# A change to a kernel

A Trainium2 kernel in raw Bass. Each change is traced through the code before it is run; then its result is given, and at the end why.

## The inputs

From the reference program:

~~~python
D_MODEL = 1024
BATCH = 1
SEQ = 512
DEPTH = 1
HEAD_DIM = 64
ATTN_GROUPS = ((128, 1), (512, 4), (2048, 16))
ATTN_HEADS_PER_GROUP = 4
ATTN_HEADS = ATTN_HEADS_PER_GROUP * len(ATTN_GROUPS)
ATTN_WIDTH = ATTN_HEADS * HEAD_DIM
ATTN_OUT_WIDTH = ATTN_HEADS_PER_GROUP * HEAD_DIM
ATTN_BLOCK = 128
ROPE_THETA = 500000.0
ROPE_DIM = HEAD_DIM // 4
RWKV_HEADS = D_MODEL // HEAD_DIM
RWKV_WIDTH = RWKV_HEADS * HEAD_DIM
DECAY_LORA = 64
ICLR_LORA = 64
GATE_LORA = 128
D_FF = 4 * D_MODEL
NORM_EPS = 1e-6
GN_EPS = 64e-5
NEG_INF = -1e30
SPLITS = (ATTN_WIDTH, ATTN_WIDTH, ATTN_WIDTH,
          RWKV_WIDTH, RWKV_WIDTH, RWKV_WIDTH,
          DECAY_LORA, ICLR_LORA, GATE_LORA,
          D_MODEL, D_MODEL)
ATTN_QKV_WIDTH = 3 * ATTN_WIDTH
SHIFT_WIDTH = 3 * RWKV_WIDTH + DECAY_LORA + ICLR_LORA + GATE_LORA
IN_WIDTH = sum(SPLITS)
DEPTH_2 = 2
PLE_DIM = 256
Q_BLOCK = 128
EPS = 1e-6
MLA_HEADS = 8
MLA_Q_RANK = 256
MLA_KV_RANK = 128
MLA_NOPE = 64
MLA_ROPE = 32
def setup_inputs(seed=0):
    out = dict(first_inputs(seed))
    for name, value in second_inputs(seed + 1).items():
        if name != "x":
            out[name + "_2"] = value
    return out
def setup_inputs(seed=0):
    import zlib
    import numpy as np
    out = dict(_drawn_inputs(seed))
    spreads = {}
    factors = {'norm_ffn_pre': 3.283,
     'iclr_a0': 5.085,
     'gn_w': 3.936,
     'gn_b': 5.45,
     'g_q_lora_2': 8.0,
     'g_kv_lora_2': 6.906,
     'g_mla_q_2': 8.0,
     'g_mla_k_2': 8.0,
     'g_diff_q_2': 4.142,
     'g_diff_k_2': 4.327,
     'lam_q1_2': 3.19,
     'lam_q2_2': 8.0,
     'lam_k2_2': 4.911,
     'g_win_q_2': 8.0,
     'g_win_k_2': 8.0,
     'conv_b_2': 4.649,
     'g_ple_in_2': 5.987}
    for name, (base, spread) in spreads.items():
        noise = np.random.default_rng([zlib.crc32(name.encode()), seed]).standard_normal(out[name].shape)
        drawn = base * np.exp(spread * noise) if base else spread * noise
        out[name] = jnp.asarray(drawn.astype(out[name].dtype))
    for name, factor in factors.items():
        out[name] = (out[name] * factor).astype(out[name].dtype)
    return out
~~~

## The kernel

This version passes the check below. Parts that the changes do not touch are left out, as marked.

~~~python
from contextlib import ExitStack
import numpy as np
import concourse.bass as bass
from concourse import mybir
F32 = mybir.dt.float32
F32R = mybir.dt.float32r
I32 = mybir.dt.int32
ALU = mybir.AluOpType
ACT = mybir.ActivationFunctionType
AX = mybir.AxisListType.X
P = 128
T = 512
NQ = T // P
D = 1024
KD = D // P
# ... lines 16 to 22 stand in the diff
AW = AH * HD
GH = 4
# ... lines 25 to 30 left out
MH, NOPE, ROPE, MV = 8, 64, 32, 64
MQ = NOPE + ROPE
QR, KVR = 256, 128
DH, DV = 4, 128
WH, WKV = 8, 2
BW = 512
# ... lines 37 to 44 stand in the diff
G_DIFF = (4, 2, 1, 1)
G_WIN = (3, 3, 1, 1)
# ... lines 47 to 54 left out
def tile_of(name, layer, row, col, rows=P, cols=P, at_row=0, at_col=0):
    return (name, layer, row, rows, col, cols, at_row, at_col)
def weight_plan():
    plan = []
    def mat(tag, name, layer, col, k=KD, row=0):
        for t in range(k):
            plan.append((tag, [tile_of(name, layer, row + t * P, col)]))
    def four(tag, tiles, k=KD):
        assert len(tiles) == 4
        for t in range(k):
            for name, layer, col in tiles:
                plan.append((tag, [tile_of(name, layer, t * P, col)]))
# ... lines 67 to 76 stand in the diff
    for t in range(KD):
        for n in range(4):
            plan.append(("v4", [tile_of("w_in", 0, t * P, 2 * AW + n * P)]))
# ... lines 80 to 87 stand in the diff
    for j in range(KD):
        plan.append(("w2", [tile_of("decay_w2", 0, 0, j * P, rows=LORA)]))
        plan.append(("a2", [tile_of("iclr_a2", 0, 0, j * P, rows=LORA, at_row=LORA)]))
# ... lines 91 to 114 left out
    for l in range(LAYERS):
# ... lines 116 to 120 left out
        c0 = QR + KVR + ROPE
# ... lines 122 to 125 left out
        for half in range(2):
# ... lines 127 to 138 left out
        def branch(b):
            for n in range(KD):
                for t in range(BW // P):
# ... lines 142 to 148 stand in the diff
        gate(1, 0, KD)
        branch(1)
# ... lines 151 to 186 left out
    at, n = {}, 0
    for name, cols in [("c", 8), ("ada_b", 48), ("norm_mix_pre", 8), ("norm_mix_post", 8), ("norm_ffn_pre", 8),
                       ("norm_ffn_post", 8), ("shift_mu", 26), ("decay_w0", 8), ("iclr_a0", 8), ("k_k", 8),
                       ("k_a", 8), ("r_k", 8), ("gn_w", 8), ("gn_b", 8)]:
        at[name] = n
        n += cols
    for name, cols in [("g_mix_2", 8), ("g_q_lora_2", 2), ("g_kv_lora_2", 1), ("g_mla_q_2", 1), ("g_mla_k_2", 1),
                       ("g_diff_q_2", 1), ("g_diff_k_2", 1), ("lam_q1_2", 1), ("lam_k1_2", 1), ("lam_q2_2", 1),
                       ("lam_k2_2", 1), ("g_diff_out_2", 1), ("g_win_q_2", 1), ("g_win_k_2", 1), ("win_sink_2", 8),
                       ("g_ffn_2", 8), ("conv_w_2", 66), ("conv_b_2", 22), ("g_ple_2", 8), ("g_ple_in_2", 8)]:
# ... lines 197 to 204 left out
M_NEAR, M_MOD4, M_MOD16, M_BAND, M_END = 0, 256, 768, 1280, 1664
# ... lines 206 to 208 left out
    row, col = i[:, None], i[None, :]
# ... lines 210 to 241 left out
    for at, d in ((M_MOD4, 4), (M_MOD16, 16)):
# ... lines 243 to 246 left out
class Signals:
    def __init__(self, nc, ctx):
        self.nc, self.ctx, self.of = nc, ctx, {}
    def __getitem__(self, name):
        if name not in self.of:
            self.of[name] = self.ctx.enter_context(self.nc.semaphore(name))
        return self.of[name]
class Counts:
    def __init__(self, eng, sem, step):
        self.eng, self.sem, self.last = eng, sem, step
        self.raised, self.seen = {}, {}
        self.turn = None
    def value(self, name, count):
        per = self.turn[1].get(name, 0) if self.turn else 0
        return count + self.turn[0] * per if per else count
    def up(self, name):
        self.raised[name] = self.raised.get(name, 0) + 1
        self.last = name
        return 1
    def own(self):
        return self.value(self.last, self.raised[self.last])
    def due(self, name, n=1):
        self.seen[name] = self.seen.get(name, 0) + n
        return self.value(name, self.seen[name])
# ... lines 271 to 274 left out
        self.counts, self.n, self.per = counts, n, per
# ... lines 276 to 293 left out
class Buffers:
    def __init__(self, nc, ctx, ncols, cols):
        def sb(name, shape, dt=F32):
            return ctx.enter_context(nc.sbuf_tensor(name, shape, dt))
        self.cols = cols
        self.raw = sb("raw", [P, RAW, TILES * P])
# ... lines 300 to 302 left out
        self.h_hi, self.h_lo = sb("h_hi", [P, KD, T], F32R), sb("h_lo", [P, KD, T], F32R)
        with nc.sbuf_tensor("plain", [P, 2 * KD + 8, T], F32) as plain:
            self.plain = plain
# ... lines 306 to 312 stand in the diff
        self.mod = sb("mod", [P, 6 * KD])
        self.col = sb("col", [P, 192])
        self.posi = sb("posi", [P, NQ], I32)
        self.arena = sb("arena", [P, ARENA * T])
        self.posrow_i = self.arena[:, 44 * T:45 * T].bitcast(I32)
        self.psum = {"a": ctx.enter_context(nc.psum_tensor("psum_a", [P, BANKS, T], F32)),
                     "d": ctx.enter_context(nc.psum_tensor("psum_d", [P, BANKS, T], F32))}
        c = self.const
        self.ident, self.ones = c[:, C_IDENT:C_IDENT + P], c[:, C_ONES:C_ONES + P]
        self.pair = c[:, C_PAIR:C_PAIR + P]
        self.zero = c[:, C_LOW1 + P - 1:C_LOW1 + P]
        self.eps, self.gn_eps = c[:, C_INV + 2:C_INV + 3], c[:, C_INV + 3:C_INV + 4]
        ar, art = self.ar, self.art
        self.A_Q, self.A_K = art(0, 6), art(6, 6)
        self.A_V = ar(12, 6).rearrange("p (q n) -> p q n", q=NQ)
        self.A_O = ar(18, 2)[:, 0:NQ * 256].rearrange("p (q n) -> p q n", q=NQ)
# ... lines 329 to 339 stand in the diff
        (self.R_R, self.R_K, self.R_V, self.R_T, self.R_SW, self.R_AA, self.R_CUM, self.R_KK) = (
            ar(4 + n) for n in range(8))
# ... lines 342 to 365 left out
    def ar(self, at, n=1, width=None):
        w = width if width is not None else n * T
        return self.arena[:, at * T:at * T + w]
# ... lines 369 to 371 left out
        at = (self.cols[name] if l is None else self.cols[name, l]) + k
        return self.par[:, at:at + 1]
    def pcs(self, name, n, l=None):
        at = self.cols[name] if l is None else self.cols[name, l]
        return self.par[:, at:at + n]
# ... lines 377 to 379 left out
        self.std, self.inv = b.ar(base + 3), b.ar(base + 4)
# ... lines 381 to 383 left out
        self.ring, self.n, self.ps, self.full, self.free = ring, n, ps, full, free
class Pe(Counts):
    def __init__(self, eng, sem, b, plan):
        super().__init__(eng, sem, "pe_step")
        self.b, self.plan, self.at, self.old_block = b, plan, 0, False
        self.opened = {"a": 0, "d": 0}
        self.input = self.output = None
    def tile(self, ring):
        n = self.opened[ring]
        self.opened[ring] += 1
        return Tile(ring, n, self.b.psum[ring][:, n % BANKS], self.sem["full_" + ring], self.sem["free_" + ring])
# ... lines 395 to 398 left out
    def new_block(self):
        return self.at % TILES == 0
    def take(self, tag, n=1):
        t = self.at
        assert all(self.plan[t + i][0] == tag for i in range(n)), (tag, self.plan[t][0], t)
        assert t // TILES == (t + n - 1) // TILES
        if t % TILES == 0:
            self.old_block = t > 0
        s, c0 = (t // TILES) % SPLIT, (t % TILES) * P
        self.at = t + n
        return self.b.w_hi[:, s, c0:c0 + n * P], self.b.w_lo[:, s, c0:c0 + n * P]
    def done_with_block(self):
        was, self.old_block = self.old_block, False
        return was
# ... lines 413 to 416 left out
def pe_product(pe, dst, tag, hi, lo, k, ready, part=None):
# ... lines 418 to 421 left out
            pe.eng.wait_ge(pe.sem["w_ready"], pe.due("w_ready"))
        wh, wl = pe.take(tag)
        m = pe.eng.matmul(dst, wh, hi(t), start=t == 0, stop=False)
        if pe.done_with_block():
            m.then_inc(pe.sem["w_used"], pe.up("w_used"))
        pe.eng.matmul(dst, wh, lo(t), start=False, stop=False)
# ... lines 428 to 430 left out
    tl = pe.tile(ring)
# ... lines 432 to 434 left out
def pe_four(pe, ring, tag, act, ready, k=KD):
    tiles = [pe.tile(ring) for _ in range(4)]
    pe.eng.wait_ge(tiles[-1].free, pe.emptied(tiles[-1]))
    for t in range(k):
        pe.eng.wait_ge(pe.sem[ready], pe.due(ready))
        for tl in tiles:
            if pe.new_block():
                pe.eng.wait_ge(pe.sem["w_ready"], pe.due("w_ready"))
            wh, wl = pe.take(tag)
            m = pe.eng.matmul(tl.ps, wh, act[0](t), start=t == 0, stop=False)
            if pe.done_with_block():
                m.then_inc(pe.sem["w_used"], pe.up("w_used"))
# ... lines 447 to 451 left out
def pe_tokens(pe, ring, tag, n, act, k=KD):
    tiles = [pe.tile(ring) for _ in range(NQ)]
    pe.eng.wait_ge(tiles[-1].free, pe.emptied(tiles[-1]))
    for t in range(k):
        if pe.new_block():
            pe.eng.wait_ge(pe.sem["w_ready"], pe.due("w_ready"))
        wh, wl = pe.take(tag, n)
# ... lines 459 to 463 left out
                m.then_inc(pe.sem["w_used"], pe.up("w_used"))
# ... lines 465 to 469 left out
def pe_plain(pe, ring, lhsT, rhs):
    tl = pe.tile(ring)
    pe.eng.wait_ge(tl.free, pe.emptied(tl))
    pe.eng.matmul(tl.ps[0:lhsT.shape[1], 0:rhs.shape[1]], lhsT, rhs, start=True, stop=True)\
        .then_inc(tl.full, pe.up("full_" + ring))
    return tl
def pe_sums(pe, src, w, which):
    tl = pe.tile("a")
# ... lines 478 to 482 left out
    tl = pe.tile("d")
# ... lines 484 to 490 left out
def pe_norm(pe, N):
    pe.eng.wait_ge(pe.sem["sum_ready"], pe.due("sum_ready"))
    pe_sums(pe, N.acc, 1, pe.b.ones[:, 0:1])
    pe.eng.wait_ge(pe.sem["norm_inv"], pe.due("norm_inv"))
    pe_spread(pe, pe.b.col[:, 188:192], 1, P)
def pe_norm_sums(pe, N):
    pe.eng.wait_ge(pe.sem["sum_ready"], pe.due("sum_ready"))
    pe_sums(pe, N.acc, 1, pe.b.ones[:, 0:1])
def pe_norm_spread(pe):
    pe.eng.wait_ge(pe.sem["norm_inv"], pe.due("norm_inv"))
    pe_spread(pe, pe.b.col[:, 188:192], 1, P)
def pe_turned(pe, srcs):
    tl = pe.tile("a")
# ... lines 504 to 508 left out
def pe_gate(pe, n=1):
    for _ in range(n):
        pe_features(pe, "a", "gate2", of(pe.b.h_hi, pe.b.h_lo))
def gates_at(s, n_units, gates):
# ... lines 513 to 522 stand in the diff
            u = units[s - lag]
            pe.eng.wait_ge(pe.sem[u.ready], pe.due(u.ready))
            if u.ready == "p_ready":
                pe.seen["e_done"] += 2
            blocks = [u.e[:, k * P:(k + 1) * P] for k in range(len(u.v))]
            for k in range(0, len(blocks), 4):
                turned[s - lag] = pe_turned(pe, blocks[k:k + 4])
        if 0 <= s - lag - 1 < n_units and units[s - lag - 1].v:
            u = units[s - lag - 1]
            pe.eng.wait_ge(turned[s - lag - 1].free, pe.taken(turned[s - lag - 1]))
            tl = pe.tile("d")
            pe.eng.wait_ge(tl.free, pe.emptied(tl))
            for k, v in enumerate(u.v):
                m = pe.eng.matmul(tl.ps[:, 0:u.width], u.pt[:, k * P:(k + 1) * P], v, start=k == 0,
                                  stop=k == len(u.v) - 1)
            m.then_inc(tl.full, pe.up("full_d"))
        if late:
            late(s)
    return tl
class Unit:
    def __init__(self, scores, v, width, s, e, pt, o, ready="e_done", masks=None, dist=None, slope=0.0, sink=None,
                 neg_lam=None):
        self.scores, self.v, self.width, self.s, self.e, self.pt, self.o = scores, v, width, s, e, pt, o
        self.ready, self.masks, self.dist, self.slope, self.sink, self.neg_lam = ready, masks, dist, slope, sink, neg_lam
def units_1(b):
    units = []
    for n in range(GH * NQ):
        h, i = n // NQ, n % NQ
        scores, v, masks = [], [], []
        for head, k0, m0 in heads_of_first_block(i, h):
            p0, t = head % 2 * HD, head // 2
            scores.append((b.A_Q[p0:p0 + HD, t, i * P:(i + 1) * P], b.A_K[p0:p0 + HD, t, k0 * P:(i + 1) * P]))
            masks.append(b.MASKS[:, m0:m0 + (i + 1 - k0) * P])
            v += [b.A_V[:, kt, head * HD:(head + 1) * HD] for kt in range(k0, i + 1)]
        w = len(v) * P
        units.append(Unit(scores, v, HD, b.A_S[:, n % 2, 0:w], b.A_E[:, n % 2, 0:w], b.A_P[:, n % 2, 0:w],
                          masks=masks, o=b.A_O[:, i, h * HD:(h + 1) * HD]))
    return units
def units_mla(b, half):
    units = []
# ... lines 563 to 570 left out
def units_diff(b, neg_lam):
    units = []
    for h in range(DH):
# ... lines 574 to 580 stand in the diff
                                  dist=dist, slope=SLOPES[WH + h], neg_lam=neg_lam,
                                  o=b.L_O[:, i, h * DV:(h + 1) * DV]))
    return units
def units_win(b, l):
    units = []
# ... lines 586 to 605 left out
def win_heads(b, l):
    r = slice(0, P)
    return [(b.L_Q[:, n], b.col[:, 142:143], r) for n in range(4)] + \
# ... lines 609 to 632 stand in the diff
        if pe.new_block():
            pe.eng.wait_ge(pe.sem["w_ready"], pe.due("w_ready"))
# ... lines 635 to 660 left out
    b, eng = pe.b, pe.eng
# ... lines 662 to 665 left out
    for src in (b.R_V, b.R_BH, b.R_KH):
# ... lines 667 to 669 left out
        tl = pe.tile("d")
# ... lines 671 to 675 left out
        tl = pe.tile("d")
# ... lines 677 to 684 left out
        tl = pe.tile("d")
# ... lines 686 to 719 left out
        tl = pe.tile("a")
# ... lines 721 to 727 left out
        tl = pe.tile("a")
# ... lines 729 to 739 left out
        tl = pe.tile("d")
# ... lines 741 to 749 left out
    b, N = pe.b, pe.b.NH
# ... lines 751 to 785 left out
    for half in range(2):
# ... lines 787 to 792 left out
        pe_attention(pe, units_mla(b, half), LAG_MLA, extra=lambda s: pe_gate(pe, gates_at(s, 16, G_MLA[2] * half)))
# ... lines 794 to 801 left out
    pe_attention(pe, units_diff(b, None), LAG_DIFF, extra=lambda s: pe_gate(pe, gates_at(s, 32, G_DIFF[1])))
# ... lines 803 to 809 left out
    pe_attention(pe, units_win(b, l), LAG_WIN, extra=lambda s: pe_gate(pe, gates_at(s, 32, G_WIN[1])))
# ... lines 811 to 824 left out
    def up(n_hidden):
        for n in range(2 * n_hidden):
            pe_features(pe, "a", "gate_up", H)
# ... lines 828 to 836 left out
    at, opened = pe.at, dict(pe.opened)
    with pe.loop(turns, w_ready=24, w_used=24, full_a=16, full_d=16, hid_lo=8):
        for half in range(2):
# ... lines 840 to 842 left out
    last = len(hidden_group(NG2 - 1))
# ... lines 844 to 850 left out
def pe_program(eng, sig, b, plan):
    pe = Pe(eng, sig, b, plan)
    H, O = of(b.h_hi, b.h_lo), of(b.o_hi, b.o_lo)
# ... lines 854 to 868 stand in the diff
        tl = pe_plain(pe, "d", b.const[:, C_PERM1:C_PERM1 + P], (b.A_Q if n < 6 else b.A_K)[:, n % 6])
# ... lines 870 to 884 stand in the diff
        pe_turned(pe, [b.A_O[:, q, f * P:(f + 1) * P] for q in range(NQ)])
# ... lines 886 to 889 left out
    for slot in range(12):
# ... lines 891 to 906 left out
    def up():
        for n in range(4):
            pe_features(pe, "a", "up1", H)
# ... lines 910 to 915 left out
    at, opened = pe.at, dict(pe.opened)
    with pe.loop(turns, w_ready=16, w_used=16, full_a=8, full_d=16, hid_lo=8):
        for half in range(2):
# ... lines 919 to 933 left out
    def bank(self):
        self.n += 1
        return self.b.psum["a"][:, (self.n - 1) % BANKS]
def act_squares(a, N, k, src, src_ready=None):
# ... lines 938 to 949 left out
        .then_inc(a.sem["free_a"], a.up("free_a"))
    a.eng.wait_ge(a.sem[a.last], a.own())
    a.eng.sem_inc(a.sem["std"], a.up("std"))
def act_norm(a, N, k, src, width, dst=None, bias=None, src_ready=None):
    act_squares(a, N, k, src, src_ready)
    act_root(a, width)
    if dst:
        act_scaled(a, N, range(k), dst, bias)
def act_scaled(a, N, ts, dst, bias=None):
# ... lines 959 to 970 left out
    a.eng.activation(a.b.R_U[:, n % 2, 1:], a.bank(), ACT.Copy).then_inc(a.sem["free_a"], a.up("free_a"))
# ... lines 972 to 977 left out
    a.eng.activation(b.R_SW, a.bank(), ACT.Sigmoid, bias=b.pc("decay_w0", j))\
        .then_inc(a.sem["free_a"], a.up("free_a"))
    a.eng.wait_ge(a.sem["full_a"], a.due("full_a"))
    a.eng.wait_ge(a.sem[a.last], a.own())
    a.eng.activation(b.R_AA, a.bank(), ACT.Sigmoid, bias=b.pc("iclr_a0", j)).then_inc(a.sem["free_a"], a.up("free_a"))
# ... lines 983 to 1003 left out
    a.eng.activation(b.R_KK, b.R_K, ACT.Square, scale=b.pc("k_k", j)).then_inc(a.sem["kk_sq"], a.up("kk_sq"))
# ... lines 1005 to 1009 left out
    a.eng.activation(b.R_SW, a.bank(), ACT.Sqrt).then_inc(a.sem["free_a"], a.up("free_a"))
# ... lines 1011 to 1019 left out
            .then_inc(a.sem["free_a"], a.up("free_a"))
# ... lines 1021 to 1034 left out
            a.eng.activation(b.R_WU[:, s], a.bank()[:, 0:P], ACT.Copy).then_inc(a.sem["free_a"], a.up("free_a"))
# ... lines 1036 to 1046 left out
    a.eng.activation(b.R_STD, a.bank(), ACT.Sqrt, bias=b.gn_eps, scale=1.0 / HD)\
        .then_inc(a.sem["free_a"], a.up("free_a"))
# ... lines 1049 to 1062 left out
        a.eng.activation(b.L_GATE[a.gate], a.bank(), ACT.Copy).then_inc(a.sem["free_a"], a.up("free_a"))
# ... lines 1064 to 1071 left out
def act_attention(a, units, lag=2, gates=0):
    n_units = len(units)
# ... lines 1074 to 1090 left out
                    .then_inc(a.sem["free_a"], a.up("free_a"))
def act_head_norms(a, heads, lhs_width, gates=0):
    b, N = a.b, a.b.NH
# ... lines 1094 to 1109 left out
                .then_inc(a.sem["free_a"], a.up("free_a"))
# ... lines 1111 to 1113 left out
def act_turned(a, gain=None):
# ... lines 1115 to 1118 left out
            .then_inc(a.sem["free_a"], a.up("free_a"))
# ... lines 1120 to 1130 left out
        a.eng.activation(slots[:, n % 2], a.bank(), ACT.Sigmoid).then_inc(a.sem["free_a"], a.up("free_a"))
# ... lines 1132 to 1259 left out
def act_program(eng, sig, b, ins):
    a = Act(eng, sig, b)
    eng.sem_inc(sig["free_a"], BANKS)
# ... lines 1263 to 1281 stand in the diff
        a.eng.activation((b.A_Q if n < 6 else b.A_K)[:, n % 6], a.bank(), ACT.Copy, scale=HD ** -0.5 if n < 6 else 1.0)\
            .then_inc(a.sem["free_a"], a.up("free_a"))
    for w0, w in ((0, 512), (512, 256)):
        for q in range(NQ):
            a.eng.wait_ge(a.sem["full_a"], a.due("full_a"))
            a.eng.wait_ge(a.sem[a.last], a.own())
            a.eng.activation(b.A_V[:, q, w0:w0 + w], a.bank()[:, 0:w], ACT.Copy)\
                .then_inc(a.sem["free_a"], a.up("free_a"))
    us = columns(units_1(b), b)
    act_attention(a, us)
    for f in range(2):
        a.eng.wait_ge(a.sem["full_a"], a.due("full_a"))
        a.eng.wait_ge(a.sem[a.last], a.own())
        a.eng.activation(b.A_T[:, f], a.bank(), ACT.Copy).then_inc(a.sem["free_a"], a.up("free_a"))
# ... lines 1296 to 1369 left out
def columns(units, b):
    for n, u in enumerate(units):
        c = 32 + 2 * (n % 32)
        u.top, u.neg, u.sum = b.col[:, 120 + n % 4:121 + n % 4], b.col[:, c:c + 1], b.col[:, c + 1:c + 2]
        u.inv, u.sunk = b.col[:, 124 + n % 4:125 + n % 4], b.col[:, 128 + n % 8:129 + n % 8]
    return units
class Dve(Counts):
# ... lines 1377 to 1379 left out
    def bank(self):
        self.n += 1
# ... lines 1382 to 1390 stand in the diff
        v.eng.wait_ge(v.sem["sq"], v.due("sq"))
        name = "sum_ready" if t == k - 1 else "sq_used"
# ... lines 1393 to 1401 left out
def dve_spread(v):
    v.eng.wait_ge(v.sem["full_d"], v.due("full_d"))
    return v.bank()
# ... lines 1405 to 1412 stand in the diff
            v.eng.scalar_tensor_tensor(N.tmp[:, t % 4], src(t), gain(t), inv, ALU.mult, ALU.mult)\
                .then_inc(v.sem["scaled"], v.up("scaled"))
            if t == k - 1:
                dve_spread_used(v)
        if t:
            v.eng.wait_ge(v.sem["act_hi"], v.due("act_hi"))
            y, high = N.tmp[:, (t - 1) % 4], hi(t - 1).bitcast(F32)
            if bias:
                v.eng.scalar_tensor_tensor(lo(t - 1), y, bias(t - 1), high, ALU.add, ALU.subtract)\
                    .then_inc(v.sem["act_lo"], v.up("act_lo"))
            else:
                v.eng.tensor_tensor(lo(t - 1), y, high, ALU.subtract).then_inc(v.sem["act_lo"], v.up("act_lo"))
def dve_norm_add(v, N, gain, last=None):
    b = v.b
    inv = dve_norm(v, N, KD)
# ... lines 1428 to 1436 left out
def dve_angles(v, pos, inv, quarter, tmp):
# ... lines 1438 to 1450 left out
    v.eng.tensor_scalar(n, n, 12582912.0, None, ALU.subtract).then_inc(v.sem["dve_step"], v.up("dve_step"))
# ... lines 1452 to 1457 left out
    if quarter:
        v.eng.wait_ge(v.sem[v.last], v.own())
        v.eng.tensor_scalar(r, r, float(np.pi / 2), None, ALU.add).then_inc(v.sem["dve_step"], v.up("dve_step"))
    v.eng.wait_ge(v.sem[v.last], v.own())
    v.eng.tensor_scalar(tmp[:, 3], r, 3.1415925, -3.1415925, ALU.min, ALU.max).then_inc(v.sem["angle"], v.up("angle"))
def dve_ada(v, first, last):
    b = v.b
# ... lines 1465 to 1482 stand in the diff
        v.eng.wait_ge(v.sem["wa_ready"], v.due("wa_ready"))
        for c in range(NQ):
# ... lines 1485 to 1520 left out
def dve_rwkv(v, j):
# ... lines 1522 to 1569 left out
    for k in range(1, 7):
# ... lines 1571 to 1577 left out
        for g in range(2):
            us = slice(4 * g, 4 * g + 4)
# ... lines 1580 to 1643 left out
def dve_rwkv_low(v, j):
# ... lines 1645 to 1647 left out
    v.eng.tensor_tensor(b.o_lo[:, j], b.R_O, b.o_hi[:, j].bitcast(F32), ALU.subtract)\
        .then_inc(v.sem["act_lo"], v.up("act_lo"))
# ... lines 1650 to 1656 stand in the diff
                v.eng.wait_ge(v.sem["e_done"], v.value("e_done", base + s - 1))
            parts = u.masks
            if u.dist is not None:
                bias = b.L_BIAS[:, (base + s) // 2 % 2, 0:u.s.shape[1]]
# ... lines 1661 to 1667 left out
            for m in parts:
                w = m.shape[1]
                v.eng.wait_ge(v.sem["full_d"], v.due("full_d"))
# ... lines 1671 to 1678 left out
        if 0 <= s - 2 < len(us) and us[s - 2].ready == "p_ready" and us[s - 2].v:
# ... lines 1680 to 1683 left out
            v.eng.reciprocal(u0.inv, u0.sum).then_inc(v.sem["dve_step"], v.up("dve_step"))
            v.eng.wait_ge(v.sem[v.last], v.own())
            v.eng.reciprocal(u1.inv, u1.sum).then_inc(v.sem["dve_step"], v.up("dve_step"))
            v.eng.wait_ge(v.sem[v.last], v.own())
            v.eng.tensor_tensor(u1.inv, u1.inv, u1.neg_lam, ALU.mult).then_inc(v.sem["dve_step"], v.up("dve_step"))
            v.eng.wait_ge(v.sem[v.last], v.own())
            v.eng.tensor_scalar(u1.e, u1.e, u1.inv, None, ALU.mult).then_inc(v.sem["dve_step"], v.up("dve_step"))
# ... lines 1691 to 1698 stand in the diff
                v.eng.tensor_copy(u.o, v.bank()[:, 0:u.width]).then_inc(v.sem["free_d"], v.up("free_d"))
            else:
# ... lines 1701 to 1704 left out
                v.eng.reciprocal(u.inv, u.sum).then_inc(v.sem["dve_step"], v.up("dve_step"))
                v.eng.wait_ge(v.sem["full_d"], v.due("full_d"))
                v.eng.wait_ge(v.sem[v.last], v.own())
                v.eng.tensor_scalar(u.o, v.bank()[:, 0:u.width], u.inv, None, ALU.mult)\
                    .then_inc(v.sem["free_d"], v.up("free_d"))
# ... lines 1710 to 1818 left out
def dve_layer(v, l):
# ... lines 1820 to 1914 left out
    for grp in range(groups + 1):
        if grp < groups:
            for n in hidden_group(grp):
# ... lines 1918 to 1920 left out
                if n == 3:
                    inv = dve_spread(v)
# ... lines 1923 to 1937 left out
    for n in range(KD):
# ... lines 1939 to 1943 left out
        v.eng.tensor_tensor(b.x[:, n], b.x[:, n], N.tmp[:, 0], ALU.add)\
            .then_inc(v.sem["x_final" if l == LAYERS - 1 else "x_ready"], v.up("x_final" if l == LAYERS - 1 else "x_ready"))
def dve_program(eng, sig, b):
    v = Dve(eng, sig, b)
    eng.sem_inc(sig["free_d"], BANKS)
    v.raised["free_d"] = BANKS
    gain = lambda at: (lambda t: b.col[:, at + t:at + t + 1])
    v.eng.wait_ge(v.sem["par_loaded"], v.due("par_loaded", 16))
# ... lines 1952 to 1963 stand in the diff
    v.eng.wait_ge(v.sem[v.last], v.own())
    v.eng.tensor_copy(b.col[:, 180:184], b.posi[:, :]).then_inc(v.sem["dve_step"], v.up("dve_step"))
    v.eng.wait_ge(v.sem[v.last], v.own())
    v.eng.tensor_copy(b.col[:, 184:188], b.col[:, 180:184]).then_inc(v.sem["dve_step"], v.up("dve_step"))
# ... lines 1968 to 1984 stand in the diff
        v.eng.wait_ge(v.sem[v.last], v.own())
        v.eng.tensor_tensor(b.A_T[:, n % 4], v.bank(), b.A_SN, ALU.mult).then_inc(v.sem["free_d"], v.up("free_d"))
        v.eng.wait_ge(v.sem[v.last], v.own())
        v.eng.tensor_tensor(t, t, b.A_C, ALU.mult).then_inc(v.sem["dve_step"], v.up("dve_step"))
        v.eng.wait_ge(v.sem[v.last], v.own())
# ... lines 1990 to 2000 stand in the diff
    v.eng.wait_ge(v.sem[v.last], v.own())
    v.eng.tensor_tensor(b.mod[:, 16:24], b.mod[:, 16:24], b.pcs("norm_mix_post", KD), ALU.mult)\
# ... lines 2003 to 2066 left out
    def downs(g):
        for n in range(KD):
            if g:
                v.eng.wait_ge(v.sem["full_d"], v.due("full_d"))
                v.eng.wait_ge(v.sem[v.last], v.own())
                v.eng.tensor_tensor(b.Y8[:, n], b.Y8[:, n], v.bank(), ALU.add)\
                    .then_inc(v.sem["free_d"], v.up("free_d"))
            else:
                v.eng.wait_ge(v.sem["full_d"], v.due("full_d"))
                v.eng.wait_ge(v.sem[v.last], v.own())
                v.eng.tensor_copy(b.Y8[:, n], v.bank()).then_inc(v.sem["free_d"], v.up("free_d"))
# ... lines 2078 to 2085 left out
            dve_setup(v, g)
    downs(FF1 // P // 4 - 1)
# ... lines 2088 to 2094 stand in the diff
    with ExitStack() as ctx:
# ... lines 2096 to 2117 stand in the diff
            eng.wait_ge(sig["stored"], 16 * KD)
        @block.gpsimd
        def _(eng):
            def split(i, s, used):
                eng.wait_ge(sig[f"raw_loaded{s}"], i * 16 + 16)
                if used is not None:
                    eng.wait_ge(sig["w_used"], used)
                hi, lo = b.w_hi[:, s % SPLIT], b.w_lo[:, s % SPLIT]
                if used is not None:
# ... lines 2127 to 2136 stand in the diff
                split(0, s, s - SPLIT + 1 if s >= SPLIT else None)
            with eng.Fori(1, blocks // RAW) as i:
# ... lines 2139 to 2149 left out
def pack_weights(inputs, plan):
    w = np.zeros((len(plan) // TILES, P, TILES, P), np.float32)
    for t, (_, pieces) in enumerate(plan):
        for name, layer, row, rows, col, cols, at_row, at_col in pieces:
            w[t // TILES, at_row:at_row + rows, t % TILES, at_col:at_col + cols] = \
# ... lines 2155 to 2162 stand in the diff
    def put(at, v):
        v = np.asarray(v).reshape(-1)
# ... lines 2165 to 2178 left out
def kernel(**inputs):
    import concourse.bacc as bacc
    from concourse.bass_utils import run_bass_kernel_spmd
    plan = weight_plan()
    inputs = {k: np.asarray(v) for k, v in inputs.items()}
    const, masks = constants()
# ... lines 2185 to 2198 left out
    ins = {k: nc.dram_tensor(f"in_{k}", a.shape, mybir.dt.from_np(a.dtype), kind="ExternalInput").ap()
# ... lines 2200 to 2204 left out
~~~

## The check

Each version is built for the chip and then run in the instruction-level simulator with its race detector on. The run must end, and the outputs must be finite and agree with the reference within bounds. A version can fail by a data race, a semaphore race, a deadlock, NaN or inf, wrong values, a read of memory that it has not written, or a refusal by the build. The simulator fills memory that was never written with NaN and refuses most reads of bytes that still belong to an earlier tile. The race detector takes semaphore waits and drains, with what follows from them, as order. Queue order serves between TensorE's matmuls and transposes, except in the row-tile case below; on another engine it does not order a compute instruction's write after an earlier compute instruction's read, whatever the distance. It also counts as data races, when nothing orders them, two engines on one PSUM bank and 32-partition quadrant, reads included; two matmuls from different row tiles of one tiling mode into one bank and quadrant; and two Pool instructions in which different Q7 cores both read or both write the same 16 partitions, the cores being counted from each operand's start partition. A wait on an engine's compute instruction covers its earlier compute instructions. Most reads of SBUF or PSUM bytes last written under another tensor's name are refused, padding included.

## Change 1, to the kernel above

~~~diff
--- before.py
+++ after.py
@@ -16,7 +16,6 @@
 TILES = 8
 RAW = 2
 SPLIT = 2
-PIECES = 4
 BANKS = 4
 ARENA = 45
 AH, HD = 12, 64
@@ -37,8 +36,9 @@
 FF2 = 2816
 PLE = 256
 KRV = (1, 0, 2)
-ADA_FIRST = 2 * D // T
-ADA_LOADS = 8
+ADA_N = 2 * D
+ADA_RING = 4
+ADA_BLOCK = 18
 NEG = -1e30
 FLOOR = -3.4e38
 G_MLA = (3, 3, 0, 1, 1)
@@ -67,10 +67,6 @@
     def pad():
         while len(plan) % TILES:
             plan.append(("pad", []))
-    def ada(g):
-        for t in range(KD):
-            for n in range(4):
-                plan.append(("ada", [tile_of("ada_w", 0, t * P, (4 * g + n) * P)]))
     four("qk", [("w_in", 0, n * P) for n in range(4)])
     for n in range(4, 2 * AW // P):
         mat("qk", "w_in", 0, n * P)
@@ -80,8 +76,7 @@
     for t in range(KD):
         for n in range(4, 6):
             plan.append(("v2", [tile_of("w_in", 0, t * P, 2 * AW + n * P)]))
-    for g in range(ADA_FIRST, 6 * D // T):
-        ada(g)
+    assert len(plan) == ADA_BLOCK * TILES
     r0 = 3 * AW
     mat("lora", "w_in", 0, r0 + 3 * D)
     mat("lora", "w_in", 0, r0 + 3 * D + P)
@@ -142,7 +137,9 @@
                     plan.append(("branch2", [("w_branch_2", (l, b), t * P, P, n * P, P, 0, 0)]))
         branch(0)
         for n in range(8):
-            mat("dqk", "w_in_2", l, c0 + n * P)
+            for t in range(KD):
+                plan.append(("dqk", [tile_of("w_in_2", l, t * P, c0 + n // DH * 512 + m * 256 + n % DH * HD, cols=HD, at_col=m * HD)
+                                     for m in range(2)]))
         for t in range(KD):
             for n in range(4):
                 plan.append(("dv", [tile_of("w_in_2", l, t * P, c0 + 1024 + n * P)]))
@@ -306,7 +303,6 @@
         split = sb("split", [P, 2 * KD + 8, T], F32R)
         self.o_hi, self.o_lo = split[:, 0:KD], split[:, KD:2 * KD]
         self.s_hi, self.s_lo = split[:, 2 * KD:2 * KD + 4], split[:, 2 * KD + 4:]
-        self.c_pair = sb("c_pair", [P, KD, 2], F32R)
         self.const = sb("const", [P, C_END])
         self.par = sb("par", [P, ncols])
         self.mark = sb("mark", [P, 2])
@@ -329,11 +325,9 @@
         self.A_S, self.A_E, self.A_P = (ar(a, 5).rearrange("p (s n) -> p s n", s=2) for a in (20, 25, 30))
         self.MASKS = ar(35, width=M_BAND)
         self.A_C, self.A_SN, self.A_T = ar(38), ar(39), art(40, 4)
-        self.ADA = ar(44)[0:2]
-        per = 4 * ADA_FIRST // ADA_LOADS
-        first = [ar(4 * i, 4) for i in range(4)]
-        rest = [self.plain[:, 4 * i:4 * i + 4].rearrange("p n t -> p (n t)") for i in range(ADA_LOADS - 4)]
-        self.ADA_RAW = [a.rearrange("p (n k c) -> p n k c", n=per, k=KD) for a in first + rest]
+        self.ADA = ar(43)
+        self.ADA_RAW = [ar(4 * i, 4) for i in range(KD - ADA_RING)]
+        self.ADA_RAW += [self.plain[:, 4 * i:4 * i + 4].rearrange("p n t -> p (n t)") for i in range(ADA_RING)]
         self.N0 = Norm(self, 18)
         self.R_U = ar(0, width=2 * 513).rearrange("p (s n) -> p s n", s=2)
         self.R_PB = self.arena[:, 1028:1028 + 4 * 129].rearrange("p (c n) -> p c n", c=NQ)
@@ -513,10 +507,12 @@
     return gates > 0 and s % (n_units // gates) == 1 and s // (n_units // gates) < gates
 def pe_attention(pe, units, lag=2, extra=None, late=None):
     n_units, turned, tl = len(units), {}, None
+    pair = 2 if units[0].ready == "p_ready" else 1
     for s in range(n_units + lag + 1):
-        if s < n_units:
-            for lhsT, rhs in units[s].scores:
-                pe_plain(pe, "d", lhsT, rhs)
+        if s < n_units and s % pair == 0:
+            for u in units[s:s + pair]:
+                for lhsT, rhs in u.scores:
+                    pe_plain(pe, "d", lhsT, rhs)
         if extra:
             extra(s)
         if 0 <= s - lag < n_units and units[s - lag].v:
@@ -574,7 +570,7 @@
         for i in range(NQ):
             dist = b.L_D[:, i]
             for m in range(2):
-                n, t, r = len(units), 2 * m + h // 2, slice(h % 2 * HD, h % 2 * HD + HD)
+                n, t, r = len(units), h, slice(m * HD, m * HD + HD)
                 units.append(Unit([(b.L_Q[r, t, i * P:(i + 1) * P], b.L_K[r, t])],
                                   [b.L_V[:, kt, h * DV:(h + 1) * DV] for kt in range(NQ)] if m else [], DV,
                                   b.L_S[:, n % 2], b.L_E6[:, n % 6], b.L_P[:, n // 2 % 2], ready="p_ready",
@@ -609,24 +605,27 @@
         [(b.L_K[:, n], b.pc("g_win_k_2", 0, l), r) for n in range(2)]
 def of(hi, lo, at=0):
     return (lambda t: hi[:, at + t, :]), (lambda t: lo[:, at + t, :])
-def pe_ada(pe, ks):
-    b, tl = pe.b, pe.tile("d")
+def pe_ada_chunk(pe, tl, raw, t, start, stop):
+    for g in range(ADA_N // T):
+        m = pe.eng.matmul(tl.ps[32 * g:32 * g + 32], pe.b.col[:, t:t + 1].to_broadcast([P, 32]),
+                          raw[:, g * T:(g + 1) * T], start=start, stop=stop)
+    return m
+def pe_ada(pe, q0):
+    tl = pe.tile("d")
     pe.eng.wait_ge(tl.free, pe.emptied(tl))
-    for t in ks:
-        if pe.new_block():
-            pe.eng.wait_ge(pe.sem["w_ready"], pe.due("w_ready"))
-        wh, wl = pe.take("ada", 4)
-        m = pe.eng.matmul(tl.ps[0:2], b.c_pair[:, t, :], wh, start=t == ks[0], stop=False)
-        if pe.done_with_block():
-            m.then_inc(pe.sem["w_used"], pe.up("w_used"))
-        m = pe.eng.matmul(tl.ps[0:2], b.c_pair[:, t, :], wl, start=False, stop=t == ks[-1])
+    for q in (q0, q0 + 1):
+        slot = KD - ADA_RING + q % ADA_RING
+        pe.eng.wait_ge(pe.sem[f"ada_loaded{slot}"], 16 * (2 + q // ADA_RING))
+        m = pe_ada_chunk(pe, tl, pe.b.ADA_RAW[slot], q % KD, q == q0, q == q0 + 1)
+        if q == q0:
+            m.then_inc(pe.sem["ada_used"], pe.up("ada_used"))
     m.then_inc(tl.full, pe.up("full_d"))
 def pe_ada_turn(pe):
     b, tl = pe.b, pe.tile("d")
     pe.eng.wait_ge(pe.sem["ada_rows"], pe.due("ada_rows"))
     pe.eng.wait_ge(tl.free, pe.emptied(tl))
-    for i in range(4):
-        m = pe.eng.matmul(tl.ps[:, i:i + 1], b.ADA[:, i * P:(i + 1) * P], b.ones[0:2, 0:1], start=True, stop=True)
+    for i in range(NQ):
+        m = pe.eng.transpose(tl.ps[:, i * P:(i + 1) * P], b.ADA[:, i * P:(i + 1) * P], b.ident)
     m.then_inc(tl.full, pe.up("full_d"))
 def pe_skip_pad(pe):
     while pe.at < len(pe.plan) and pe.plan[pe.at][0] == "pad":
@@ -854,15 +853,15 @@
     pe.eng.wait_ge(pe.sem["c_silu"], pe.due("c_silu"))
     tl = pe.tile("d")
     pe.eng.wait_ge(tl.free, pe.emptied(tl))
-    for g, raw in enumerate(b.ADA_RAW):
-        pe.eng.wait_ge(pe.sem[f"ada_loaded{g}"], 16)
-        for i in range(raw.shape[1]):
-            n = g * raw.shape[1] + i
-            for t in range(KD):
-                m = pe.eng.matmul(tl.ps[:, n:n + 1], raw[:, i, t], b.col[:, t:t + 1], start=t == 0, stop=t == KD - 1)
+    for t, raw in enumerate(b.ADA_RAW):
+        if t == KD - 2:
+            pe.eng.wait_ge(pe.sem["const_loaded"], pe.due("const_loaded", 16))
+            pe_norm_sums(pe, b.N0)
+        pe.eng.wait_ge(pe.sem[f"ada_loaded{t}"], 16)
+        m = pe_ada_chunk(pe, tl, raw, t, t == 0, t == KD - 1)
     m.then_inc(tl.full, pe.up("full_d"))
-    pe.eng.wait_ge(pe.sem["loaded"], pe.due("loaded", NLOAD * 16))
-    pe_norm(pe, b.N0)
+    pe_ada_turn(pe)
+    pe_norm_spread(pe)
     raws = pe_four(pe, "a", "qk", H, "act_lo") + [pe_features(pe, "a", "qk", H) for n in range(4, 12)]
     for n in range(12):
         pe.eng.wait_ge(raws[n].free, pe.taken(raws[n]))
@@ -870,15 +869,13 @@
     pe_tokens(pe, "a", "v4", 4, H)
     v = pe_tokens(pe, "a", "v2", 2, H)
     pe.eng.wait_ge(pe.sem["qk_ready"], pe.due("qk_ready"))
-    pe.eng.wait_ge(pe.sem["c_ready"], pe.due("c_ready"))
     pe.eng.wait_ge(v.free, pe.taken(v))
-    def ada(s, half=0):
-        if s < 16 and s and s % 2 == 0 and not half:
+    def ada(s):
+        if s == KD:
             pe_ada_turn(pe)
-        if s < 16:
-            k = 2 * (s % 2 * 2 + half)
-            pe_ada(pe, range(k, k + 2))
-    last = pe_attention(pe, units_1(b), extra=ada, late=lambda s: ada(s, 1))
+        if s < 2 * KD and s % 2:
+            pe_ada(pe, s - 1)
+    last = pe_attention(pe, units_1(b), extra=ada)
     pe_ada_turn(pe)
     pe.eng.wait_ge(last.free, pe.taken(last))
     for f in range(2):
@@ -1263,19 +1260,20 @@
     a.raised["free_a"] = BANKS
     eng.dma_start(b.par[:, :], ins["params"]).then_inc(sig["par_loaded"], 16)
     eng.dma_start(b.x[:, :, :], ins["x"].rearrange("(k p) t -> p k t", p=P)).then_inc(sig["x_loaded"], 16)
+    eng.dma_start(b.const[:, :], ins["const"]).then_inc(sig["const_loaded"], 16)
     for dst, src in ((b.posrow_i, ins["pos_rows"]), (b.posi[:, :], ins["pos_cols"]),
-                     (b.const[:, :], ins["const"]), (b.MASKS, ins["masks"][:, 0:M_BAND])):
+                     (b.MASKS, ins["masks"][:, 0:M_BAND])):
         eng.dma_start(dst, src).then_inc(sig["loaded"], 16)
     a.eng.wait_ge(a.sem["par_loaded"], a.due("par_loaded", 16))
     a.eng.activation(b.col[:, 0:8], b.pcs("c", KD), ACT.Sigmoid).then_inc(a.sem["sigmoid_c"], a.up("sigmoid_c"))
-    a.eng.wait_ge(a.sem["loaded"], a.due("loaded", NLOAD * 16))
+    h, hl = of(b.h_hi, b.h_lo)
+    a.eng.wait_ge(a.sem["const_loaded"], a.due("const_loaded", 16))
+    a.eng.wait_ge(a.sem["x_loaded"], a.due("x_loaded", 16))
+    act_norm(a, b.N0, KD, lambda t: b.x[:, t], D, h, bias=lambda t: b.mod[:, t:t + 1])
     for dst in (b.A_SN, b.A_C):
         a.eng.wait_ge(a.sem["angle"], a.due("angle"))
         a.eng.wait_ge(a.sem[a.last], a.own())
         a.eng.activation(dst, b.A_T[:, 3], ACT.Sin).then_inc(a.sem["sine"], a.up("sine"))
-    h, hl = of(b.h_hi, b.h_lo)
-    a.eng.wait_ge(a.sem["x_loaded"], a.due("x_loaded", 16))
-    act_norm(a, b.N0, KD, lambda t: b.x[:, t], D, h, bias=lambda t: b.mod[:, t:t + 1])
     for n in range(12):
         a.eng.wait_ge(a.sem["full_a"], a.due("full_a"))
         a.eng.wait_ge(a.sem[a.last], a.own())
@@ -1382,9 +1380,11 @@
         return self.b.psum["d"][:, (self.n - 1) % BANKS]
     def each(self, mask, n):
         return mask.unsqueeze(1).to_broadcast([P, n, mask.shape[1]])
-def dve_norm(v, N, k):
+def dve_norm(v, N, k, between=None):
     dve_sums(v, N, k)
     dve_inverse(v)
+    if between:
+        between()
     return dve_spread(v)
 def dve_sums(v, N, k):
     for t in range(k):
@@ -1405,8 +1405,8 @@
 def dve_spread_used(v):
     v.eng.wait_ge(v.sem[v.last], v.own())
     v.eng.sem_inc(v.sem["free_d"], v.up("free_d"))
-def dve_norm_split(v, N, k, src, gain, hi, lo, bias=None):
-    inv = dve_norm(v, N, k)
+def dve_norm_split(v, N, k, src, gain, hi, lo, bias=None, between=None):
+    inv = dve_norm(v, N, k, between)
     for t in range(k + 1):
         v.eng.wait_ge(v.sem[v.last], v.own())
         if t < k:
@@ -1465,18 +1465,19 @@
     v.eng.wait_ge(v.sem["full_d"], v.due("full_d"))
     v.eng.wait_ge(v.sem[v.last], v.own())
     if first:
-        v.eng.tensor_copy(b.ADA, v.bank()[0:2]).then_inc(v.sem["free_d"], v.up("free_d"))
+        v.eng.tensor_copy(b.ADA, v.bank()).then_inc(v.sem["free_d"], v.up("free_d"))
     else:
-        v.eng.tensor_tensor(b.ADA, b.ADA, v.bank()[0:2], ALU.add).then_inc(v.sem["free_d"], v.up("free_d"))
+        v.eng.tensor_tensor(b.ADA, b.ADA, v.bank(), ALU.add).then_inc(v.sem["free_d"], v.up("free_d"))
     if last:
         v.eng.wait_ge(v.sem[v.last], v.own())
         v.eng.sem_inc(v.sem["ada_rows"], v.up("ada_rows"))
-def dve_ada_turn(v, g):
-    b, at, c0 = v.b, 4 * g, v.b.cols["ada_b"] + 4 * g
+def dve_ada_turn(v, r):
+    b, n, c0 = v.b, ADA_N // P, v.b.cols["ada_b"]
     v.eng.wait_ge(v.sem["full_d"], v.due("full_d"))
     v.eng.wait_ge(v.sem[v.last], v.own())
-    v.eng.tensor_tensor(b.mod[:, at:at + 4], v.bank()[:, 0:4], b.par[:, c0:c0 + 4], ALU.add)\
-        .then_inc(v.sem["free_d"], v.up("free_d"))
+    out, bias = (t[:, at:at + n].rearrange("p (g i) -> p g i", i=NQ) for t, at in ((b.mod, r * n), (b.par, c0 + r * n)))
+    turned = v.bank().rearrange("p (i g k) -> p g i k", i=NQ, k=32)[:, :, :, 0]
+    v.eng.tensor_tensor(out, turned, bias, ALU.add).then_inc(v.sem["free_d"], v.up("free_d"))
 def dve_rwkv_input(v, j, step):
     b, n = v.b, 2 + 3 * j
     if step == 1:
@@ -1650,7 +1651,8 @@
 def dve_attention(v, us, lag=2, extra=None, late=None):
     b, eng = v.b, v.eng
     base = v.counts.get("e_done", 0)
-    for s in range(len(us) + lag + 1):
+    late_by = 1 if us[0].ready == "p_ready" else 0
+    for s in range(len(us) + lag + 1 + late_by):
         if s < len(us):
             u = us[s]
             if base + s - 1 > 0:
@@ -1691,8 +1693,8 @@
             v.eng.wait_ge(v.sem[v.last], v.own())
             v.eng.scalar_tensor_tensor(u1.e, u0.e, u0.inv, u1.e, ALU.mult, ALU.add)\
                 .then_inc(v.sem["p_ready"], v.up("p_ready"))
-        if 0 <= s - lag - 1 < len(us) and us[s - lag - 1].v:
-            u = us[s - lag - 1]
+        if 0 <= s - lag - 1 - late_by < len(us) and us[s - lag - 1 - late_by].v:
+            u = us[s - lag - 1 - late_by]
             if u.ready == "p_ready":
                 v.eng.wait_ge(v.sem["full_d"], v.due("full_d"))
                 v.eng.wait_ge(v.sem[v.last], v.own())
@@ -1952,12 +1954,17 @@
     v.eng.wait_ge(v.sem["sigmoid_c"], v.due("sigmoid_c"))
     v.eng.tensor_tensor(b.col[:, 0:8], b.col[:, 0:8], b.pcs("c", KD), ALU.mult)\
         .then_inc(v.sem["c_silu"], v.up("c_silu"))
-    v.eng.wait_ge(v.sem[v.last], v.own())
-    v.eng.tensor_copy(b.c_pair[:, :, 0], b.col[:, 0:8]).then_inc(v.sem["dve_step"], v.up("dve_step"))
-    v.eng.wait_ge(v.sem[v.last], v.own())
-    v.eng.tensor_tensor(b.c_pair[:, :, 1], b.col[:, 0:8], b.c_pair[:, :, 0].bitcast(F32), ALU.subtract)\
-        .then_inc(v.sem["c_ready"], v.up("c_ready"))
+    def modulation():
+        dve_ada(v, True, True)
+        dve_ada_turn(v, 0)
+        v.eng.wait_ge(v.sem[v.last], v.own())
+        v.eng.scalar_tensor_tensor(b.col[:, 16:24], b.mod[:, 8:16], 1.0, b.pcs("norm_mix_pre", KD), ALU.add, ALU.mult)\
+            .then_inc(v.sem["dve_step"], v.up("dve_step"))
+    h, hl = of(b.h_hi, b.h_lo)
+    v.eng.wait_ge(v.sem["x_loaded"], v.due("x_loaded", 16))
+    dve_norm_split(v, b.N0, KD, lambda t: b.x[:, t], gain(16), h, hl, bias=lambda t: b.mod[:, t:t + 1], between=modulation)
     pos = b.Y8[:, 7]
+    v.eng.wait_ge(v.sem["const_loaded"], v.due("const_loaded", 16))
     v.eng.wait_ge(v.sem["loaded"], v.due("loaded", NLOAD * 16))
     v.eng.wait_ge(v.sem[v.last], v.own())
     v.eng.tensor_copy(pos, b.posrow_i).then_inc(v.sem["dve_step"], v.up("dve_step"))
@@ -1968,17 +1975,6 @@
     for quarter in (0, 1):
         dve_angles(v, pos, b.const[:, C_INV:C_INV + 1], quarter, b.A_T)
         v.eng.wait_ge(v.sem["sine"], v.due("sine"))
-    v.eng.wait_ge(v.sem["full_d"], v.due("full_d"))
-    c0, n0 = b.cols["ada_b"], 4 * ADA_FIRST
-    v.eng.wait_ge(v.sem[v.last], v.own())
-    v.eng.tensor_tensor(b.mod[:, 0:n0], v.bank()[:, 0:n0], b.par[:, c0:c0 + n0], ALU.add)\
-        .then_inc(v.sem["free_d"], v.up("free_d"))
-    v.eng.wait_ge(v.sem[v.last], v.own())
-    v.eng.scalar_tensor_tensor(b.col[:, 16:24], b.mod[:, 8:16], 1.0, b.pcs("norm_mix_pre", KD), ALU.add, ALU.mult)\
-        .then_inc(v.sem["dve_step"], v.up("dve_step"))
-    h, hl = of(b.h_hi, b.h_lo)
-    v.eng.wait_ge(v.sem["x_loaded"], v.due("x_loaded", 16))
-    dve_norm_split(v, b.N0, KD, lambda t: b.x[:, t], gain(16), h, hl, bias=lambda t: b.mod[:, t:t + 1])
     for n in range(12):
         t = (b.A_Q if n < 6 else b.A_K)[:, n % 6]
         v.eng.wait_ge(v.sem["full_d"], v.due("full_d"))
@@ -1990,11 +1986,12 @@
         v.eng.tensor_tensor(t, t, b.A_T[:, n % 4], ALU.add)\
             .then_inc(v.sem["qk_ready" if n == 11 else "dve_step"], v.up("qk_ready" if n == 11 else "dve_step"))
     def ada(s):
-        if s and s % 2 == 0:
-            dve_ada_turn(v, ADA_FIRST + s // 2 - 1)
-        dve_ada(v, s % 2 == 0, False)
-    dve_attention(v, columns(units_1(b), b), extra=ada, late=lambda s: dve_ada(v, False, s % 2 == 1))
-    dve_ada_turn(v, ADA_FIRST + 7)
+        if s == KD:
+            dve_ada_turn(v, 1)
+        if s % 2:
+            dve_ada(v, s % KD == 1, s % KD == KD - 1)
+    dve_attention(v, columns(units_1(b), b), extra=ada)
+    dve_ada_turn(v, 2)
     v.eng.wait_ge(v.sem[v.last], v.own())
     v.eng.scalar_tensor_tensor(b.col[:, 24:32], b.mod[:, 32:40], 1.0, b.pcs("norm_ffn_pre", KD), ALU.add, ALU.mult)\
         .then_inc(v.sem["dve_step"], v.up("dve_step"))
@@ -2088,7 +2085,7 @@
     dve_norm_add(v, b.N1, lambda t: b.mod[:, 40 + t:41 + t])
     for l in range(LAYERS):
         dve_layer(v, l)
-NLOAD = 4
+NLOAD = 3
 def build(nc, ins, out, plan):
     blocks = len(plan) // TILES
     cols, ncols = param_columns()
@@ -2096,22 +2093,36 @@
         b = Buffers(nc, ctx, ncols, cols)
         sig = Signals(nc, ctx)
         for name in ([f"raw_loaded{s}" for s in range(RAW)]
-                     + [f"ada_loaded{g}" for g in range(ADA_LOADS)]
-                     + ["par_loaded", "x_loaded", "c_silu", "w_ready", "w_used", "w_high", "x_final", "stored", "loaded", "c_ready", "free_a", "free_d",
+                     + [f"ada_loaded{t}" for t in range(KD)]
+                     + ["par_loaded", "const_loaded", "x_loaded", "c_silu", "ada_used", "w_ready", "w_used", "w_high", "x_final", "stored", "loaded", "free_a", "free_d",
                         "full_a", "full_d"]):
             sig[name]
         block = ctx.enter_context(nc.Block())
         @block.sync
         def _(eng):
             w = ins["weights"]
-            for g, raw in enumerate(b.ADA_RAW):
-                eng.dma_start(raw.rearrange("p n k c -> p (n k c)"), ins["ada"][g]).then_inc(sig[f"ada_loaded{g}"], 16)
+            def load(first, last):
+                with eng.Fori(first // RAW, last // RAW) as i:
+                    for s in range(RAW):
+                        eng.wait_ge(sig["w_ready"], i * RAW + (s + 1 - RAW))
+                        eng.dma_start(b.raw[:, s], w[i * RAW + s]).then_inc(sig[f"raw_loaded{s}"], 16)
+            def modulation(first, last):
+                for q in range(first, last):
+                    if q >= ADA_RING:
+                        pairs = (q - ADA_RING) // 2
+                        eng.wait_ge(sig["ada_used"], pairs + 1 if q % 2 == 0 else min(pairs + 2, KD))
+                    slot = KD - ADA_RING + q % ADA_RING
+                    eng.dma_start(b.ADA_RAW[slot], ins["ada"][KD + q]).then_inc(sig[f"ada_loaded{slot}"], 16)
+            for t, raw in enumerate(b.ADA_RAW):
+                eng.dma_start(raw, ins["ada"][t]).then_inc(sig[f"ada_loaded{t}"], 16)
             for s in range(RAW):
                 eng.dma_start(b.raw[:, s], w[s]).then_inc(sig[f"raw_loaded{s}"], 16)
-            with eng.Fori(1, blocks // RAW) as i:
-                for s in range(RAW):
-                    eng.wait_ge(sig["w_ready"], i * RAW + (s + 1 - RAW))
-                    eng.dma_start(b.raw[:, s], w[i * RAW + s]).then_inc(sig[f"raw_loaded{s}"], 16)
+            load(RAW, ADA_BLOCK)
+            eng.wait_ge(sig["full_d"], 1)
+            modulation(0, ADA_RING)
+            load(ADA_BLOCK, ADA_BLOCK + RAW)
+            modulation(ADA_RING, 2 * KD)
+            load(ADA_BLOCK + RAW, blocks)
             for n in range(KD):
                 eng.wait_ge(sig["x_final"], n + 1)
                 eng.dma_start(out[n * P:(n + 1) * P], b.x[:, n]).then_inc(sig["stored"], 16)
@@ -2127,10 +2138,7 @@
                     eng.tensor_tensor(b.mark[:, 1:2], b.mark[:, 0:1], b.mark[:, 0:1], ALU.add)
                 eng.tensor_scalar(hi, b.raw[:, s], 1.0, 0.0, ALU.mult, ALU.add).then_inc(sig["w_high"], 1)
                 eng.wait_ge(sig["w_high"], i * RAW + s + 2)
-                for q in range(PIECES):
-                    c = slice(q * TILES * P // PIECES, (q + 1) * TILES * P // PIECES)
-                    m = eng.tensor_tensor(lo[:, c], b.raw[:, s, c], hi[:, c].bitcast(F32), ALU.subtract)
-                m.then_inc(sig["w_ready"], 1)
+                eng.tensor_tensor(lo, b.raw[:, s], hi.bitcast(F32), ALU.subtract).then_inc(sig["w_ready"], 1)
             eng.memset(b.mark[:, :], 0.0).then_inc(sig["w_high"], 1)
             eng.wait_ge(sig["w_high"], 1)
             for s in range(RAW):
@@ -2155,8 +2163,8 @@
                 inputs[name][layer][row:row + rows, col:col + cols]
     return w.reshape(len(plan) // TILES, P, TILES * P)
 def pack_ada(inputs):
-    w = inputs["ada_w"][0][:, 0:4 * ADA_FIRST * P].reshape(KD, P, ADA_LOADS, -1, P)
-    return np.ascontiguousarray(w.transpose(2, 1, 3, 0, 4)).reshape(ADA_LOADS, P, -1)
+    w = inputs["ada_w"][0].reshape(KD, P, 6 * D // ADA_N, ADA_N)
+    return np.ascontiguousarray(w.transpose(2, 0, 1, 3)).reshape(-1, P, ADA_N)
 def pack_params(inputs):
     cols, n = param_columns()
     p = np.zeros((P, n), np.float32)
~~~

### Trace

1. Hunks in order.
- Constants: PIECES dropped; ADA_N=2048, ADA_RING=4, ADA_BLOCK=18.
- Plan: "ada" tiles removed, an assert added, "dqk" tiles built from two 64-column halves.
- Buffers: c_pair removed; ADA becomes `ar(43)` on 128 partitions; ADA_RAW is eight [P,2048] slots.
- pe_attention: scores issued two units at a time for p_ready units. units_diff: tile h, rows m*64.
- PE ada: fp32 column-tile chunks, transposes, ring slots, `ada_used`.
- Start-up on PE, ACT and DVE: `const_loaded` split off, norm moved before the angles, `between`.
- dve_attention: late_by. dve_ada and dve_ada_turn reshaped. NLOAD=3.
- Sync: segmented loads. Pool: one subtract. pack_ada: reshaped.

2. Plan. Is the assert true? "qk" has 32+8*8=96 tiles, "v4" 32, "v2" 16: 144 = 18*8. The removal takes 8*32=256 tiles, 32 blocks, so block parity for SPLIT and RAW is kept. "dqk" keeps 8 tiles per n.

3. "dqk" meaning. The old unit read tile 2m+h//2, rows h%2*64, which is column m*256+h*64. The new tile n holds columns `n // DH*512 + m*256 + n % DH*HD` at `at_col=m*HD`; units_diff reads tile h, rows m*64. These are the same columns, with q in n 0-3 and k in n 4-7. The gain columns are per partition, packed in unprinted lines; both layouts give each half one 64-wide head.

4. Chunk matmul. `tl.ps[32 * g:32 * g + 32]` with a [P,32] stationary and [P,512] moving: K=128, M=32, N=512, one bank, output starts 0/32/64/96. The start flag clears bits per bank × quadrant, as the Trainium skill's PSUM page says, so four groups in four quadrants stay independent. All use the full row range, so no two row tiles meet in a bank. Both operands are F32. All 128 rows of the bank are written before `tensor_copy(b.ADA, v.bank())`.

5. Turn. Each transpose i puts ADA row 32g+k at column i*128+32g+k. `"p (i g k) -> p g i k"` with k=0 gives (g,i) = matrix column g*512+i*128+p, and `mod` column r*16+4g+i matches. 3*16=48 is the width of ada_b. Four transposes in one bank accumulate nothing.

6. Start-up order on ring d. PE: chunks are d0 (full_d 1), the turn is d1, the spread d2. DVE: dve_sums, dve_inverse, then modulation takes d0 and d1, then dve_spread takes d2. Equal order. Could the sums at t==6 block? They need sum_ready, that is ACT squares (const_loaded, x_loaded) and DVE sums, none of which needs d0. pe_norm_sums opens ring a only. The turn waits ada_rows, raised inside `between` after d0; norm_inv was raised before it. No cycle.

7. Waits removed. PE and ACT no longer wait on "loaded". PE reads const (ones, ident, PERM1) after const_loaded; ACT reads eps after it. Masks and positions are read by DVE after `NLOAD * 16` = 48, from exactly three DMAs. The mod bias on ACT follows `scaled`, raised after modulation. col[:,16:24] is covered by the own-wait at the head of the split loop.

8. Does the early norm write bytes that a still-flying DMA fills? posrow_i is slot 44 and masks are 35-37.5; N0 starts at 18 with std at +3 and inv at +4; its full extent is unprinted. ADA_RAW in the arena ends at slot 15. No printed overlap appears.

9. ADA at 43 is A_T[:,3]. First use: PE's transposes read it, DVE waits full_d for the turn, then dve_angles writes tmp[:,3]. RoPE also uses A_T[:, n%4] on DVE, complete before the attention's first tensor_copy through the own-wait. ACT's A_T writes after attention are slots 40 and 41.

10. Ring. modulation(0,4) fills slots 4-7 after full_d≥1, when d0's matmuls are complete. PE waits 16*(2+q//4): 32 for q=0..3, 48 for q=4..7, 80 for q=12..15. q=4 waits ada_used≥1 (q 0 consumed); q=5 waits 2, the first chunk of the next pair, which covers q 1. q=9 waits 4; q=14 waits 6; q=15 waits 7, reached by q=12. q=12 itself needs 5 (q=8's chunk). Each refill waits only on chunks already loaded, and each DMA on a slot starts after the previous one was awaited.

11. Does holding back weights starve PE? Before attention 18 blocks are used. load(18,20) needs w_ready 17 and 18; block 17's split needs w_used≥16, met in v2. Attention takes no weight. Pool splits block 18 once w_used≥17. PE's first lora matmul comes after all 16 chunks, and modulation does not wait for weights. No deadlock.

12. Ring bytes in `plain` 0:16 underlie o_hi/o_lo of `split`. They are read under the name that wrote them. Old start-up already wrote pos in Y8[:,7] while these slots were filled, so Y8[:,7] lies elsewhere. Writes of o come after PE's later full_a signals, which cover the chunks.

13. Attention 1. PE s=1,3,5,7 chunk pairs q 0..7; DVE same s, last at 7; both turn at s=8; s=9..15 the rest, and the final turn follows the loop on both. DVE's guard on extra is unprinted; the old unguarded DVE ada(s) against PE's `s < 16` agrees with calls only below 16. col[:,0:8] stays: unit columns are 32-95 and 120-135.

14. Pairing. For even s, PE issues S(s), S(s+1), then PV(s-lag-1) if that unit is odd. DVE takes S(s), S(s+1), then at step s+1 PV(s-lag-1) through late_by. This holds for even lag; with odd lag the PV would precede S(s+1) on PE but follow it on DVE. LAG_DIFF is unprinted; late_by is exactly the shift an even lag requires. Row tiles now alternate, but into separate ring banks, and the skill says MATMULs complete in program order, so full_d counts stay ordered. Four banks: S(s+1) reuses S(s-2)'s bank, freed at DVE step s-2. The loop is lengthened by one for the last PV.

15. Pool: one subtract over [P,1024] after w_high; each core keeps its own partitions. pack_ada gives index r*8+t, matching `ins["ada"][KD + q]`.

16. Nothing printed fails. The riskiest new access is the DMA refill of slots 4-7 against PE's reads, closed by `wait_ge(sig["ada_used"], pairs + 1 if q % 2 == 0 else min(pairs + 2, KD))`. Residual doubt lies in the unprinted LAG_DIFF and N0 extent, where a fault would be swapped tiles or a race. A pass is forecast.

Verdict before the run: it passes the check (chance of passing: 79 in 100).

### Result

The version passed the check. It also gave the right result on a Trainium2 chip.

## Why change 1 passed

A near version deadlocked:

~~~text
DeadlockException: Deadlock detected!
simulate(): machine quiescent with 39 timeline(s) still parked — deadlock:
  core 0 I-17000: parked on SemWait { wait: SyncWait { sync_type: semaphore, id: 123, ant_name: Some("full_a"), wait_mode: sem_ge_imm, wait_value: Some(27), wait_reg: None }, receive_overhead_ns: 4 }
  core 0 I-218: parked on SemWait { wait: SyncWait { sync_type: semaphore, id: 116, ant_name: Some("w_used"), wait_mode: sem_ge_reg, wait_value: None, wait_reg: Some("Pool_tmp_205") }, receive_overhead_ns: 35 }
[cut]
~~~

From that version to this one:

~~~diff
--- before.py
+++ after.py
@@ -2121,7 +2121,7 @@
             eng.wait_ge(sig["full_d"], 1)
             modulation(0, ADA_RING)
-            load(ADA_BLOCK, ADA_BLOCK + 2 * RAW)
+            load(ADA_BLOCK, ADA_BLOCK + RAW)
             modulation(ADA_RING, 2 * KD)
-            load(ADA_BLOCK + 2 * RAW, blocks)
+            load(ADA_BLOCK + RAW, blocks)
             for n in range(KD):
                 eng.wait_ge(sig["x_final"], n + 1)
~~~

The easiest place to break was the one sync queue, which issues both the weight loads and the modulation refills. In this version `load(ADA_BLOCK, ADA_BLOCK + RAW)` fetches blocks 18 and 19. By `i * RAW + (s + 1 - RAW)` it waits for `w_ready` 17 and 18, meaning blocks 16 and 17 are split. Block 17's split needs `w_used` 16, raised in "v2", so `modulation(ADA_RING, 2 * KD)` starts without needing attention to finish.

The near version's `ADA_BLOCK + 2 * RAW` adds waits for 19 and 20. Value 20 needs block 19's split, whose `used` is 18. Only the first matmul of block 18 raises that, a "lora" matmul after attention. But at s=5 PE waits for q=4 at 48, a DMA queued behind that load. Sync waits on Pool, Pool on PE, PE on sync.

The message fits: the `w_used` wait through `Pool_tmp_205` is likely that split, and `full_a` 27 likely the attention tile after the stall. One norm tile, 12 qk, 8 v and five turned tiles make 26, the five inferred from mask widths because `heads_of_first_block` is not printed.

The rule comes from the code: in-order sync waits may not precede refills that PE needs to meet them. The chip run also gave the right result.

The trace in hindsight. The forecast was right, and step 11 decided it: "load(18,20) needs w_ready 17 and 18; block 17's split needs w_used≥16" recounts correctly. One phrase there is false: "modulation does not wait for weights". `modulation(ADA_RING, 2 * KD)` follows that load in the sync queue, so it starts only after `w_ready` 18; the near version died on exactly this coupling. Step 16 named the `ada_used` refill as riskiest; its counts in step 10 hold, but the near version's fault was the load bound.

Steps 8, 12, 13 and 14 rested partly on left-out lines: N0's extent, the place of Y8, the guard on `extra`, and LAG_DIFF. The pass settles those doubts for the simulator, and the right chip result shows no harm there in that run.

To carry over. When one in-order DMA queue interleaves two streams, take the largest semaphore value each segment waits for and check that its producer can reach it without data queued behind that segment.
